# A change to a kernel

A Trainium2 kernel in Tile for eight cores. Each change is traced through the code before it is run; then its result is given, and at the end why.

## The inputs

From the reference program:

~~~python
D_MODEL = 2048
BATCH = 1
SEQ = 256
DEPTH = 1
CHUNK = 64
MEM_LEN = 256
Q_BLOCK = 128
TOKEN_BLOCK = 128
EPS = 1e-6
ROPE_THETA = 10000.0
A_WIDTH = D_MODEL // 2
A_HEADS = 8
A_HEAD_DIM = A_WIDTH // A_HEADS
IDX_HEADS = 16
IDX_DIM = 64
TOP_K_MAX = 256
POOL_WIDTH = D_MODEL // 4
POOL_WINDOWS = (2, 4, 8, 16)
POOL_GROUP = POOL_WIDTH // 4
M_WIDTH = D_MODEL // 4
M_HEADS = 4
M_HEAD_DIM = M_WIDTH // M_HEADS
IN_SPLITS = (A_WIDTH, A_WIDTH, A_WIDTH, IDX_HEADS * IDX_DIM, IDX_DIM, IDX_HEADS, POOL_WIDTH, M_WIDTH)
IN_WIDTH = 3 * A_WIDTH + IDX_HEADS * IDX_DIM + IDX_DIM + IDX_HEADS + POOL_WIDTH + M_WIDTH
MIX_WIDTH = A_WIDTH + POOL_WIDTH + M_WIDTH
PEER_HEADS = 8
N_KEYS = 128
N_EXPERTS = N_KEYS * N_KEYS
PEER_TOPK = 16
PEER_KEY_DIM = 256
kernel_name = 'hybrid_dsa_pool_mem_peer_block'
_drawn_inputs = setup_float32
def setup_float32(seed: int = 0) -> dict:
    key = jax.random.key(0)
    ks = jax.random.split(key, 20)
    f32 = jnp.float32
    def nrm(k, shape, scale):
        return jax.random.normal(k, shape, f32) * scale
    def gain(k, shape):
        return 1.0 + 0.02 * jax.random.normal(k, shape, f32)
    L = DEPTH
    return {
        'x': jax.random.normal(ks[0], (BATCH, SEQ, D_MODEL), f32),
        'mem': jax.random.normal(ks[1], (BATCH, MEM_LEN, D_MODEL), f32),
        'attn_norm_gain': gain(ks[2], (L, D_MODEL)),
        'w_in': nrm(ks[3], (L, D_MODEL, IN_WIDTH), D_MODEL ** -0.5),
        'q_norm_gain': gain(ks[4], (L, A_HEAD_DIM)),
        'k_norm_gain': gain(ks[5], (L, A_HEAD_DIM)),
        'pool_w': nrm(ks[6], (L, len(POOL_WINDOWS), POOL_GROUP, POOL_GROUP), POOL_GROUP ** -0.5),
        'pool_scale': gain(ks[7], (L, POOL_WIDTH)),
        'mem_norm_gain': gain(ks[8], (L, D_MODEL)),
        'w_mem_kv': nrm(ks[9], (L, D_MODEL, 2 * M_WIDTH), D_MODEL ** -0.5),
        'mq_norm_gain': gain(ks[10], (L, M_HEAD_DIM)),
        'mk_norm_gain': gain(ks[11], (L, M_HEAD_DIM)),
        'w_out': nrm(ks[12], (L, MIX_WIDTH, D_MODEL), MIX_WIDTH ** -0.5),
        'ffn_norm_gain': gain(ks[13], (L, D_MODEL)),
        'peer_w_q': nrm(ks[14], (L, D_MODEL, PEER_HEADS * PEER_KEY_DIM), D_MODEL ** -0.5),
        'peer_sub_keys_1': nrm(ks[15], (L, N_KEYS, PEER_KEY_DIM // 2), (PEER_KEY_DIM // 2) ** -0.5),
        'peer_sub_keys_2': nrm(ks[16], (L, N_KEYS, PEER_KEY_DIM // 2), (PEER_KEY_DIM // 2) ** -0.5),
        'peer_u': nrm(ks[17], (L, N_EXPERTS, D_MODEL), D_MODEL ** -0.5),
        'peer_v': nrm(ks[18], (L, N_EXPERTS, D_MODEL), 0.5),
    }
def setup_float32(seed=0):
    import zlib
    import numpy as np
    out = dict(_drawn_inputs(seed))
    spreads = {}
    factors = {'q_norm_gain': 14.053,
     'k_norm_gain': 11.666,
     'mem_norm_gain': 6.411,
     'mq_norm_gain': 6.713,
     'mk_norm_gain': 7.367,
     'pool_scale': 8.0,
     'ffn_norm_gain': 5.012}
    for name, (base, spread) in spreads.items():
        noise = np.random.default_rng([zlib.crc32(name.encode()), seed]).standard_normal(out[name].shape)
        drawn = base * np.exp(spread * noise) if base else spread * noise
        out[name] = jnp.asarray(drawn.astype(out[name].dtype))
    for name, factor in factors.items():
        out[name] = (out[name] * factor).astype(out[name].dtype)
    return out
def setup_inputs():
    return {k: jnp.asarray(v).astype(jnp.bfloat16) for k, v in setup_float32(0).items()}
~~~

## The kernel

This version passes the check below.

~~~python
import numpy as np
import concourse.bass as bass
from concourse import mybir
from concourse.alu_op_type import AluOpType as A
BF = mybir.dt.bfloat16
F16 = mybir.dt.float16
F32 = mybir.dt.float32
U32 = mybir.dt.uint32
AF = mybir.ActivationFunctionType
X = mybir.AxisListType.X
GROUPS = [list(range(8))]
C8 = ("core_a", "core_b", "hbm")
C4 = ("core_a", "core_b")
NEG = -1.0e30
EPS = 1e-6
def input_shard_spec():
    return {
        "w_out": (None, None, C8),
        "w_mem_kv": (None, None, C8),
        "peer_w_q": (None, None, C8),
        "peer_u": (None, C8, None),
        "peer_v": (None, C8, None),
        "ffn_norm_gain": (None, C8),
        "pool_w": (None, C4, None, None),
        "pool_scale": (None, C4),
    }
def _tables():
    pos = np.arange(256, dtype=np.float32)
    def cs(half):
        inv = (np.float32(10000.0) ** (-np.arange(half, dtype=np.float32) / np.float32(half))).astype(np.float32)
        ang = (pos[:, None] * inv[None, :]).astype(np.float32)
        c, s = np.cos(ang), np.sin(ang)
        return np.concatenate([c, c], 1), np.concatenate([-s, s], 1)
    c1, s1 = cs(64)
    c2, s2 = cs(32)
    def tok(t):
        return np.ascontiguousarray(t.reshape(2, 128, -1).transpose(1, 0, 2)).astype(np.float32)
    rope_i = tok(np.concatenate([c2, s2], 1))
    rope_q = tok(np.concatenate([c1, s1], 1))
    band = np.zeros((4, 256, 256), np.float32)
    for g, w in enumerate((2, 4, 8, 16)):
        for t2 in range(256):
            lo = max(t2 + 1 - w, 0)
            band[g, lo:t2 + 1, t2] = 1.0 / (t2 + 1 - lo)
            band[g, t2, t2] -= 1.0
    chunk = np.arange(256) // 64
    causal = np.where(chunk[None, :] <= chunk[:, None], 0.0, NEG).astype(np.float32)
    cm = np.zeros((8, 32, 256), np.float32)
    for c in range(8):
        for tt in range(2):
            cm[c, tt * 16:(tt + 1) * 16] = causal[tt * 128 + c * 16: tt * 128 + (c + 1) * 16]
    ib = np.zeros((8, 128, 24), np.float32)
    ib[:, :, 0:16] = np.arange(16)
    for c in range(8):
        ib[c, :, 16] = 16 * c
        ib[c, :, 17] = c % 2
        ib[c, :, 18] = 1 - c % 2
        ib[c, :, 19] = 1 if c < 4 else 0
        ib[c, :, 20] = 0 if c < 4 else 1
    sel = np.zeros((128, 2, 32), np.float32)
    for p in range(128):
        for j in range(2):
            sel[p, j, j * 16 + p % 16] = 1
    return rope_i, rope_q, band.astype(np.float16), cm, ib, sel
def kernel(tc, ins, outs):
    nc = tc.nc
    out = outs[0]
    ri_np, rq_np, band_np, cm_np, ib_np, sel_np = _tables()
    ri_d = nc.inline_tensor(ri_np, name="ri_tab")
    rq_d = nc.inline_tensor(rq_np, name="rq_tab")
    band_d = nc.inline_tensor(band_np, name="band_tab")
    cm_d = nc.inline_tensor(cm_np, name="cm_tab")
    ib_d = nc.inline_tensor(ib_np, name="ib_tab")
    sel_d = nc.inline_tensor(sel_np, name="sel_tab")
    pid = nc.sync.partition_id()
    pair = pid // 2
    pid_v = nc.vector.partition_id()
    pid_s = nc.scalar.partition_id()
    V, S, P, T = nc.vector, nc.scalar, nc.gpsimd, nc.tensor
    dma = nc.sync.dma_start
    def after(i, j):
        tc.add_manual_dep(i.ins, j.ins.name, mybir.DependencyInfo(mybir.DependencyClass.Sync, mybir.DependencyReason.DATA), reason="pace the DMA queue")
    x = ins["x"][0]
    mem = ins["mem"][0]
    w_in = ins["w_in"][0].rearrange("(k p) c -> p k c", p=128)
    w_mem = ins["w_mem_kv"][0].rearrange("(p k) c -> p k c", p=128)
    w_out = ins["w_out"][0].rearrange("(k p) c -> p k c", p=128)
    w_q = ins["peer_w_q"][0].rearrange("(R m j t) c -> m R j (t c)", R=8, m=8, j=16)
    pu_ = ins["peer_u"][0].rearrange("(a p) d -> p a d", p=128)
    pq_ = ins["peer_u"][0].rearrange("(a b i) (q d) -> a q i b d", b=4, i=32, q=4)
    pv_ = ins["peer_v"][0].rearrange("(a p) d -> p a d", p=128)
    S.preload_act_table_set("natural_log_exp_and_others")
    keep = tc.alloc_tile_pool(name="keep", bufs=1)
    k = keep
    idf = k.tile([128, 128], F32, name="idf")
    P.memset(idf[:], 1.0)
    P.affine_select(out=idf[:], in_=idf[:], pattern=[[-1, 128]], compare_op=A.is_equal, fill=0.0, base=0, channel_multiplier=1)
    idb = k.tile([128, 128], BF, name="idb")
    V.tensor_copy(idb[:], idf[:])
    idh = k.tile([128, 128], F16, name="idh")
    V.tensor_copy(idh[:], idf[:])
    epst = k.tile([128, 1], F32, name="epst")
    V.memset(epst[:], EPS)
    ones = k.tile([128, 1], BF, name="ones")
    V.memset(ones[:], 1.0)
    onesb = k.tile([8, 128], BF, name="onesb")
    V.memset(onesb[:], 1.0)
    onesf = k.tile([128, 128], F32, name="onesf")
    V.memset(onesf[:], 1.0)
    UT = k.tile([128, 16, 2048], BF, name="UT")
    kT = k.tile([128, 2, 128], F32, name="kT")
    x2T = k.tile([128, 2, 256], F32, name="x2T")
    rstd_t = k.tile([128, 2], F32, name="rstd_t")
    fl = k.tile([128, 24], F32, name="fl")
    rbc = k.tile([128, 256], BF, name="rbc")
    gx = k.tile([128, 3, 256], BF, name="gx")
    hn = k.tile([128, 16, 256], BF, name="hn")
    ps = tc.alloc_tile_pool(name="ps", bufs=1, space=bass.MemoryType.PSUM)
    def pA(shape, dt=F32, name="pA"):
        return ps.tile(shape, dt, name=name, tag="A", bufs=4)
    PE, ACT, DVE, POOL = mybir.EngineType.PE, mybir.EngineType.Activation, mybir.EngineType.DVE, mybir.EngineType.Pool
    def pR(shape, dt=F32):
        return ps.tile(shape, dt, name="pR", tag="R", bufs=4)
    e = tc.alloc_tile_pool(name="early", bufs=1)
    def et(shape, dt, name, tag=None, bufs=1):
        return e.tile(shape, dt, name=name, tag=tag or name, bufs=bufs)
    class Exchange:
        def __init__(self, bufs, sems, stream=None):
            self.ctx = tc.collective(replica_groups=GROUPS, shared_outs=bufs, sems=sems, stream=stream)
            self.cc = self.ctx.__enter__()
            self.sems = list(self.cc.sems)
        def send(self, parts, **kw):
            sem = self.sems.pop(0)
            inc = 0
            for dst, src, rp, ra in parts:
                inc += self.cc.remote_dma_broadcast_einops(dst, src, remote_sem=sem, **({"repeat": rp} if rp else {"rearrange": ra}), **kw)
            self.cc.wait_inc(sem, inc, acquire=[p[0] for p in parts])
            if self.ctx:
                self.ctx.__exit__(None, None, None)
                self.ctx = None
        def gather(self, dst, src, pattern, **kw):
            self.send([(dst, src, pattern, None)], **kw)
    rc = et([128, 2, 256], F32, "rc")
    mask = et([128, 2, 256], BF, "mask")
    wz = et([128, 256], BF, "wz")
    V.memset(wz[:], 0.0)
    grow = et([32, 128], BF, "grow")
    V.memset(grow[:], 0.0)
    dma(out=grow[0:16, :], in_=ins["attn_norm_gain"][0].rearrange("(k p) -> k p", p=128))
    pdma = nc.gpsimd.dma_start
    xt = et([128, 2, 2048], BF, "xt", "s")
    wA = et([128, 16, 208], BF, "wA", "wA")
    def load_wA(q4):
        dma(out=wA[:, 4 * q4:4 * q4 + 4, 0:128], in_=w_in[:, 4 * q4:4 * q4 + 4, bass.ds(pid * 128 + 3072, 128)])
        dma(out=wA[:, 4 * q4:4 * q4 + 4, 128:208], in_=w_in[:, 4 * q4:4 * q4 + 4, 4096:4176])
    for q4 in range(4):
        if q4 == 2:
            load_wA(0)
        dma(out=xt[:, :, q4 * 512:q4 * 512 + 512], in_=x.rearrange("(j p) d -> p j d", p=128)[:, :, q4 * 512:q4 * 512 + 512])
    for q4 in range(1, 4):
        load_wA(q4)
    rope_i = et([128, 2, 128], F32, "rope_i")
    dma(out=rope_i[:], in_=ri_d[:, :, :])
    mt = [et([128, 2048], BF, f"m{j}", f"m{j}") for j in range(2)]
    for j in range(2):
        dma(out=mt[j][:], in_=mem[j * 128:(j + 1) * 128, :])
    wM = et([128, 16, 128], BF, "wM")
    dma(out=wM[:], in_=w_mem)
    wk_ = et([128, 16, 128], BF, "wk_", "wk_")
    dma(out=wk_[:], in_=w_in[:, :, bass.ds(pid * 128 + 1024, 128)])
    sel = et([128, 2, 32], F32, "sel")
    pdma(out=sel[:], in_=sel_d[:, :, :])
    dma(out=fl[:], in_=ib_d[bass.ds(pid, 1), :, :].rearrange("o p f -> (o p) f"))
    gmb = et([128, 16], BF, "gmb")
    pdma(out=gmb[:], in_=ins["mem_norm_gain"][0].rearrange("(p k) -> p k", k=16))
    cm = et([32, 256], F32, "cm")
    dma(out=cm[:], in_=cm_d[bass.ds(pid, 1), :, :].rearrange("o p f -> (o p) f"))
    grow2 = et([32, 128], BF, "grow2")
    V.memset(grow2[:], 0.0)
    gf = et([128, 2], BF, "gf")
    pdma(out=gf[:], in_=ins["ffn_norm_gain"][0].rearrange("(p t) -> p t", t=2))
    pdma(out=grow2[2:3, :], in_=ins["pool_scale"][:, :])
    pdma(out=grow2[3:4, :], in_=ins["mq_norm_gain"][:, :])
    pdma(out=grow2[4:5, :], in_=ins["mk_norm_gain"][:, :])
    rope = et([128, 2, 256], F32, "rope")
    dma(out=rope[:], in_=rq_d[:, :, :])
    gb = et([128, 2, 128], BF, "gb")
    for i, nme in enumerate(("q_norm_gain", "k_norm_gain")):
        dma(out=gb[:, i, :], in_=ins[nme][:, :].to_broadcast([128, 128]))
    band = et([128, 2, 256], F16, "band")
    dma(out=band[:], in_=band_d[bass.ds(pair, 1), :, :].rearrange("o (k p) f -> p (o k) f", p=128))
    pw = et([128, 128], BF, "pw")
    dma(out=pw[:], in_=ins["pool_w"][0, 0])
    wD = et([128, 16, 128], BF, "wD")
    ex1 = Exchange([rc[:], mask[:]], 3)
    order_ = tc.manual_schedule(engines={PE, ACT, DVE, POOL})
    order_.__enter__()
    def copy_scaled(dst, src, scale):
        S.activation(dst, src, AF.Copy, scale=scale)
    def fill(n):
        w = pR([128, 256])
        for _ in range(n):
            T.matmul(w[:], wz[:, 0:128], wz[:], start=True, stop=True)
    fill(14)
    gT = et([128, 32], F32, "gT")
    gtp = pR([128, 32], BF)
    T.transpose(gtp[:], grow[:, :], idb[0:32, 0:32])
    V.tensor_copy(gT[:, 0:16], gtp[:, 0:16])
    ss4 = et([128, 2, 2], F32, "ss4")
    junk = et([128, 2, 1024], BF, "junk", "xf")
    def sq_x(j, hf):
        S.activation(junk[:, hf, :], xt[:, j, hf * 1024:hf * 1024 + 1024], AF.Square, accum_out=ss4[:, j, hf:hf + 1])
    xp = et([128, 16, 256], BF, "xp", "xhi")
    whi, wlo = (UT[:, 2 * i:2 * i + 2, :].rearrange("p a b -> p (a b)")[:, 0:3328].rearrange("p (k c) -> p k c", k=16) for i in range(2))
    wfull = UT[:, 4:8, :].rearrange("p a b -> p (a b)").bitcast(F32)[:, 0:3328].rearrange("p (k c) -> p k c", k=16)
    tps = [pA([128, 4, 256], BF) for _ in range(4)]
    def tp_x(q4):
        for kk in range(4):
            c = q4 * 4 + kk
            for j in range(2):
                T.transpose(tps[q4][:, kk, j * 128:(j + 1) * 128], xt[:, j, c * 128:(c + 1) * 128], idb[:])
    zA = [pR([128, 208]) for _ in range(2)]
    def zmm(w, q4, first=False, last=False):
        for kk in range(4):
            c = q4 * 4 + kk
            for j in range(2):
                T.matmul(zA[j][:], xp[:, c, j * 128:(j + 1) * 128], w[:, c, :], start=(first and kk == 0), stop=(last and kk == 3))
    def copy_x(q4, eng):
        eng(xp[:, 4 * q4:4 * q4 + 4, :], tps[q4][:])
    def split_w(q4, n):
        for c in range(4 * q4, 4 * q4 + 4):
            V.tensor_scalar(out=whi[:, c, :], in0=wA[:, c, :], scalar1=gT[:, c:c + 1], scalar2=None, op0=A.mult)
        for c in range(4 * q4, 4 * q4 + 4):
            if c < 4 * q4 + n:
                V.scalar_tensor_tensor(out=wlo[:, c, :], in0=wA[:, c, :], scalar=gT[:, c:c + 1], in1=whi[:, c, :], op0=A.mult, op1=A.subtract)
            else:
                P.tensor_tensor(out=wfull[:, c, :], in0=wA[:, c, :], in1=gT[:, c:c + 1].to_broadcast([128, 208]), op=A.mult)
                P.tensor_tensor(out=wlo[:, c, :], in0=wfull[:, c, :], in1=whi[:, c, :], op=A.subtract)
    for q4 in range(4):
        tp_x(q4)
        fill(3)
    copy_x(0, S.copy)
    copy_x(1, S.copy)
    split_w(0, 2)
    copy_x(2, V.tensor_copy)
    copy_x(3, V.tensor_copy)
    split_w(1, 3)
    split_w(2, 3)
    split_w(3, 3)
    for j, hf in ((0, 0), (1, 0), (0, 1), (1, 1)):
        sq_x(j, hf)
    zmm(whi, 0, True)
    zmm(wlo, 0)
    for q4 in (1, 2):
        zmm(whi, q4)
        zmm(wlo, q4)
    zmm(whi, 3)
    zmm(wlo, 3, last=True)
    fill(9)
    qkT = et([64, 3, 256], F32, "qkT")
    rts = []
    for j in range(2):
        z3 = zA[j][:, 0:192].rearrange("p (h d) -> p h d", h=3)
        c2, sa, sb_ = (rope_i[:, j, a:b].unsqueeze(1).to_broadcast([128, 3, b - a]) for a, b in ((0, 64), (64, 96), (96, 128)))
        r = et([128, 3, 64], F32, "ri", "rq", 2)
        t2 = et([128, 3, 64], F32, "ti", "tq2", 2)
        rts.append(r)
        V.tensor_tensor(out=r[:], in0=z3, in1=c2, op=A.mult)
        V.tensor_tensor(out=t2[:, :, 0:32], in0=z3[:, :, 32:64], in1=sa, op=A.mult)
        V.tensor_tensor(out=t2[:, :, 32:64], in0=z3[:, :, 0:32], in1=sb_, op=A.mult)
        V.tensor_tensor(out=r[:], in0=r[:], in1=t2[:], op=A.add)
    def inverse(ss, nm):
        lnm = et([128, 2], F32, nm + "ln")
        r = et([128, 2], F32, nm + "r")
        S.activation(lnm[:], ss, AF.Ln, scale=1.0 / 2048, bias=epst[:])
        S.activation(r[:], lnm[:], AF.Exp, scale=-0.5)
        return lnm, r
    def block_scale(ss, nm):
        tot = pR([128, 2])
        T.matmul(tot[:], onesf[:], ss, start=True, stop=True)
        sums = et([128, 3], F32, nm + "sum")
        lns = et([128, 1], F32, nm + "lns")
        s = et([128, 1], F32, nm + "s")
        S.activation(sums[:, 0:2], tot[:], AF.Copy, accum_out=sums[:, 2:3])
        S.activation(lns[:], sums[:, 2:3], AF.Ln, scale=1.0 / (256 * 2048), bias=epst[:])
        S.activation(s[:], lns[:], AF.Exp, scale=-0.5)
        return lns, s
    ssx = et([128, 2], F32, "ssx")
    P.tensor_tensor(out=ssx[:], in0=ss4[:, :, 0], in1=ss4[:, :, 1], op=A.add)
    wMg = et([128, 16, 128], F16, "wMg")
    for q4 in range(4):
        sl = slice(4 * q4, 4 * q4 + 4)
        P.tensor_tensor(out=wMg[:, sl, :], in0=wM[:, sl, :], in1=gmb[:, sl].unsqueeze(2).to_broadcast([128, 4, 128]), op=A.mult)
    lnx, rx = inverse(ssx[:], "sx")
    dg = et([128, 2, 128], F32, "dg", "wk")
    for j in range(2):
        copy_scaled(dg[:, j, :], idf[:], rx[:, j:j + 1])
    wi = et([128, 2, 2], F32, "wi")
    for j in range(2):
        S.copy(wi[:, j, :], zA[j][:, bass.ds(pid_s * 2 + 192, 2)])
    for j in range(2):
        tq = pR([64, 3, 128])
        for h in range(2):
            T.transpose(tq[:, h, :], rts[j][:, h, :], idf[:])
        T.matmul(tq[:, 2, :], rts[j][:, 2, :], dg[:, j, :], start=True, stop=True)
        V.tensor_copy(qkT[:, :, j * 128:(j + 1) * 128], tq[:])
        fill(1)
    ssm = et([128, 2], F32, "ssm")
    def sq_mem(j):
        S.activation(UT[:, 14 + j, :], mt[j][:], AF.Square, accum_out=ssm[:, j:j + 1])
    sq_mem(0)
    lnsx, sx = block_scale(ssx[:], "sx")
    fill(6)
    gs = et([128, 16], F32, "gs")
    copy_scaled(gs[:], gT[:, 0:16], sx[:])
    xf = et([128, 16, 256], F16, "xf", "xf")
    def xf_act(c):
        copy_scaled(xf[:, c, :], tps[c // 4][:, c % 4, :], gs[:, c:c + 1])
    def xf_dve(c):
        return V.tensor_scalar(out=xf[:, c, :], in0=tps[c // 4][:, c % 4, :], scalar1=gs[:, c:c + 1], scalar2=None, op0=A.mult)
    def scaled_eps(lnm, lns, nm):
        d = et([128, 2], F32, nm + "d")
        P.tensor_tensor(out=d[:], in0=lnm[:], in1=lns[:].to_broadcast([128, 2]), op=A.subtract)
        rv = et([128, 2], F32, nm + "v")
        S.activation(rv[:], d[:], AF.Exp, scale=-0.5)
        em = et([128, 2], F32, nm + "e")
        S.activation(em[:], d[:], AF.Exp)
        P.tensor_scalar(out=em[:], in0=em[:], scalar1=EPS, scalar2=None, op0=A.mult)
        return em, rv
    spart = et([128, 2, 256], F32, "spart")
    for j in range(2):
        raw = [pR([128, 256]) for _ in range(2)]
        for h in (1, 0):
            T.matmul(raw[h][:], qkT[:, h, j * 128:(j + 1) * 128], qkT[:, 2, :], start=True, stop=True)
        r1 = et([128, 256], F32, "r1", "zs", 2)
        S.activation(r1[:], raw[1][:], AF.Relu)
        V.tensor_scalar(out=spart[:, j, :], in0=raw[0][:], scalar1=0.0, scalar2=wi[:, j, 0:1], op0=A.max, op1=A.mult)
        V.scalar_tensor_tensor(out=spart[:, j, :], in0=r1[:], scalar=wi[:, j, 1:2], in1=spart[:, j, :], op0=A.mult, op1=A.add)
        ex1.send([(rc[:, j, :], spart[:, j, :], None, "R (S p) f -> S (R p) f")])
        for c in (2 * j, 2 * j + 1):
            xf_act(c)
    for c in range(4, 12):
        d = xf_dve(c)
        if c == 8:
            gate = d
    for c in range(12, 16):
        xf_act(c)
    epsx, rvx = scaled_eps(lnx, lnsx, "ex")
    tpm = []
    def tp_m(q4):
        tp = pA([128, 4, 256], BF)
        tpm.append(tp)
        for kk in range(4):
            c = q4 * 4 + kk
            for j in range(2):
                T.transpose(tp[:, kk, j * 128:(j + 1) * 128], mt[j][:].rearrange("t (p k) -> t k p", k=16)[:, c, :], idb[:])
    mf = [et([128, 8, 256], BF, f"mf{i}", t) for i, t in enumerate(("wA", "mf1"))]
    def proj(act, w, between=None, bank=pR):
        z = bank([128, 2, 128])
        for j in range(2):
            if j and between:
                between()
            for c in range(16):
                T.matmul(z[:, j, :], act(c)[:, j * 128:(j + 1) * 128], w[:, c, :], start=(c == 0), stop=(c == 15))
        return z
    def xfc(c):
        return xf[:, c, :]
    def inv_rms(z, em, nm):
        ss = et([128, 2], F32, nm + "ss")
        rs = et([128, 2], F32, nm + "rs")
        for j in range(2):
            jk = et([128, 128], F32, "jk", "jk", 1)
            S.activation(jk[:], z[:, j, :], AF.Square, accum_out=ss[:, j:j + 1])
        for j in range(2):
            S.activation(rs[:, j:j + 1], ss[:, j:j + 1], AF.Ln, scale=1.0 / 128, bias=em[:, j:j + 1])
        S.activation(rs[:], rs[:], AF.Exp, scale=-0.5)
        return rs
    def to_T(src, dst, scale=None, dve=False):
        tq = pR([128, 256], F16)
        for j in range(2):
            T.transpose(tq[:, j * 128:(j + 1) * 128], src[:, j, :], idh[:])
        if dve and scale is None:
            V.tensor_copy(dst, tq[:])
        elif dve:
            V.tensor_scalar(out=dst, in0=tq[:], scalar1=scale, scalar2=None, op0=A.mult)
        elif scale is None:
            S.copy(dst, tq[:])
        else:
            copy_scaled(dst, tq[:], scale)
    SC = 128.0 ** -0.5
    def mf_act(q4):
        S.copy(mf[q4 // 2][:, 4 * (q4 % 2):4 * (q4 % 2) + 4, :], tpm[q4][:])
    def mf_dve(q4):
        V.tensor_copy(mf[q4 // 2][:, 4 * (q4 % 2):4 * (q4 % 2) + 4, :], tpm[q4][:])
    tp_m(0)
    mf_act(0)
    sq_mem(1)
    zk_ = pR([128, 2, 128])
    def k_proj(j, cs):
        for c in cs:
            T.matmul(zk_[:, j, :], xf[:, c, j * 128:(j + 1) * 128], wk_[:, c, :], start=(c == 0), stop=(c == 11))
    seen = [0, 1, 2, 3, 4, 5, 12, 13, 6, 7, 14, 15, 8, 9, 10, 11]
    k_proj(0, seen[:10])
    gtp = pR([128, 32], BF)
    T.transpose(gtp[:], grow2[:, :], idb[0:32, 0:32])
    V.tensor_copy(gT[:, 16:32], gtp[:, 0:16])
    V.tensor_copy(gT[:, 16:18], gf[:])
    tp_m(1)
    mf_dve(1)
    k_proj(0, seen[10:])
    scp = pR([32, 256])
    for j in range(2):
        T.matmul(scp[:], sel[:, j, :], rc[:, j, :], start=(j == 0), stop=(j == 1))
    sc = et([32, 256], F32, "sc")
    arrived = V.tensor_tensor(out=sc[:], in0=scp[:], in1=cm[:], op=A.add)
    for q4 in (2, 3):
        tp_m(q4)
        mf_act(q4)
    k_proj(1, seen)
    wqv = et([128, 2, 16, 128], BF, "wqv", "s")
    wqkv = {"q": wqv[:, 0], "k": wk_[:], "v": wqv[:, 1]}
    dma(out=wqkv["q"], in_=w_in[:, :, bass.ds(pid * 128, 128)])
    chain = []
    chain.append(dma(out=wD[:], in_=w_in[:, :, bass.ds(pair * 128 + 4176 + (pid % 2) * 512, 128)]))
    for hf in range(2):
        chain.append(dma(out=wqkv["v"][:, hf * 8:hf * 8 + 8, :], in_=w_in[:, hf * 8:hf * 8 + 8, bass.ds(pid * 128 + 2048, 128)]))
    wo = et([128, 16, 256], BF, "wo", "xhi")
    for hf in range(2):
        chain.append(dma(out=wo[:, hf * 8:hf * 8 + 8, :], in_=w_out[:, hf * 8:hf * 8 + 8, :]))
    wq = et([128, 8, 512], BF, "wq", "xlo")
    wq_first = [dma(out=wq[:, m, :], in_=w_q[m]) for m in range(2)]
    xc = et([128, 2, 256], BF, "xc")
    chain.append(dma(out=xc[:], in_=x.rearrange("(j p) d -> p j d", p=128)[:, :, bass.ds(pid * 256, 256)]))
    keyn = et([128, 2, 128], BF, "keyn")
    chain.append(dma(out=keyn[:, 0, :], in_=ins["peer_sub_keys_1"][0]))
    chain.append(dma(out=keyn[:, 1, :], in_=ins["peer_sub_keys_2"][0]))
    un = []
    def load_uq(a):
        t = keep.tile([128, 2048], BF, name="un", tag="un", bufs=4)
        un.append(t)
        return [dma(out=t[32 * q:32 * q + 32, :].rearrange("p (b d) -> p b d", b=4), in_=pq_[a, q]) for q in range(4)]
    ropeA = et([128, 2, 2, 128], F32, "ropeA")
    ropeB = et([128, 2, 2, 128], F32, "ropeB")
    def rope_tables(i):
        P.tensor_tensor(out=ropeA[:, i], in0=rope[:, :, 0:128], in1=gb[:, i, :].unsqueeze(1).to_broadcast([128, 2, 128]), op=A.mult)
        P.tensor_tensor(out=ropeB[:, i, :, 0:64], in0=rope[:, :, 128:192], in1=gb[:, i, 64:128].unsqueeze(1).to_broadcast([128, 2, 64]), op=A.mult)
        P.tensor_tensor(out=ropeB[:, i, :, 64:128], in0=rope[:, :, 192:256], in1=gb[:, i, 0:64].unsqueeze(1).to_broadcast([128, 2, 64]), op=A.mult)
    rope_tables(1)
    rope_tables(0)
    rs1 = inv_rms(zk_, epsx, "k")
    zs = et([128, 2, 128], F32, "zs", "zs", 2)
    for j in range(2):
        copy_scaled(zs[:, j, :], zk_[:, j, :], rs1[:, j:j + 1])
    lnm, rvm = inverse(ssm[:], "sm")
    epsn = et([128, 2], F32, "epsn")
    S.activation(epsn[:], lnm[:], AF.Exp)
    P.tensor_scalar(out=epsn[:], in0=epsn[:], scalar1=EPS, scalar2=None, op0=A.mult)
    P.tensor_tensor(out=rvm[:], in0=rvm[:], in1=fl[:, 20:21].to_broadcast([128, 2]), op=A.mult)
    gkf = et([128, 1], F32, "gkf")
    P.tensor_tensor(out=gkf[:], in0=gT[:, 20:21], in1=fl[:, 19:20], op=A.mult)
    kh = et([128, 2, 128], F16, "kh")
    r = et([128, 2, 128], F32, "rq", "rq", 2)
    t2 = et([128, 2, 128], F32, "tq2", "tq2", 2)
    P.tensor_tensor(out=r[:], in0=zs[:], in1=ropeA[:, 1], op=A.mult)
    P.tensor_tensor(out=t2[:, :, 0:64], in0=zs[:, :, 64:128], in1=ropeB[:, 1, :, 0:64], op=A.mult)
    P.tensor_tensor(out=t2[:, :, 64:128], in0=zs[:, :, 0:64], in1=ropeB[:, 1, :, 64:128], op=A.mult)
    P.tensor_tensor(out=kh[:], in0=r[:], in1=t2[:], op=A.add)
    khT = et([128, 256], F16, "khT")
    zM = proj(lambda c: mf[c // 8][:, c % 8, :], wMg, bank=pA)
    kvr = et([128, 8, 256], F16, "kvr", "wk_")
    amr = et([128, 8, 256], BF, "amr", "wA")
    pmr = et([128, 8, 256], BF, "pmr", "mf1")
    plr = et([128, 8, 256], BF, "plr", "m0")
    ex2 = Exchange([kvr[:], plr[:], amr[:], pmr[:]], 4, "b")
    rsk = inv_rms(zM, epsn, "km")
    kn = et([128, 2, 128], F16, "kn")
    vmz = et([128, 2, 128], F16, "vmz")
    for j in range(2):
        copy_scaled(kn[:, j, :], zM[:, j, :], rsk[:, j:j + 1])
    for j in range(2):
        copy_scaled(vmz[:, j, :], zM[:, j, :], rvm[:, j:j + 1])
    kmz = et([128, 256], F16, "kmz")
    kv = et([128, 256], F16, "kv")
    zq_ = proj(xfc, wqkv["q"])
    to_T(kn, kmz[:], gkf[:])
    m8 = et([32, 8], F32, "m8")
    wk = et([32, 256], F32, "wk")
    cur = sc
    for it in range(8):
        d = V.max(out=m8[:], in_=cur[:])
        if it == 1:
            early = d
        if it == 5:
            late = d
        if it < 7:
            V.match_replace(out=wk[:], in_to_replace=m8[:], in_values=cur[:], imm_value=-3.0e38)
            cur = wk
    bias = et([32, 256], BF, "bias")
    chosen = V.tensor_scalar(out=bias[:], in0=sc[:], scalar1=m8[:, 7:8], scalar2=NEG, op0=A.is_lt, op1=A.mult)
    ex1.send([(mask[:, j, :], bias[j * 16:(j + 1) * 16, :], "R p f -> S (R p) f", None) for j in range(2)])
    kv_sum = P.tensor_tensor(out=kv[:], in0=kmz[:], in1=vmz[:].rearrange("p j d -> p (j d)"), op=A.add)
    ex2.gather(kvr[:], kv[:], "R p f -> S p R f")
    class Attend:
        def __init__(self, qTt, kTt, val, rsc, use_mask):
            self.q, self.k, self.v, self.rsc, self.m = qTt, kTt, val, rsc, use_mask
            self.lg, self.pb, self.ex = [], [], []
        def logits(self):
            for j in range(2):
                lg = pR([128, 256])
                self.lg.append(lg)
                T.matmul(lg[:], self.q[:, j * 128:(j + 1) * 128], self.k, start=True, stop=not self.m)
            for j in range(2):
                if self.m:
                    T.matmul(self.lg[j][:], idb[:], mask[:, j, :], start=False, stop=True)
        def exps(self, js=(0, 1)):
            for j in js:
                mx = et([128, 1], F32, "mx", "mx", 4)
                V.tensor_reduce(out=mx[:], in_=self.lg[j][:], axis=X, op=A.max)
                V.tensor_scalar(out=mx[:], in0=mx[:], scalar1=self.rsc[:, j:j + 1], scalar2=-1.0, op0=A.mult, op1=A.mult)
                pe = et([128, 256], BF, "pe", "pe", 4)
                sm = et([128, 1], F32, "sm", "sm", 4)
                S.activation(pe[:], self.lg[j][:], AF.Exp, scale=self.rsc[:, j:j + 1], bias=mx[:], accum_out=sm[:])
                self.ex.append((pe, sm))
        def norms(self, js=(0, 1)):
            for j in js:
                pe, sm = self.ex[j]
                V.reciprocal(sm[:], sm[:])
                pb = et([128, 256], BF, "pb", "pb", 4)
                V.tensor_scalar(out=pb[:], in0=pe[:], scalar1=sm[:], scalar2=None, op0=A.mult)
                self.pb.append(pb)
        def transposed(self):
            self.pT = et([128, 2, 256], BF, "pT", "rq", 2)
            for j in range(2):
                tp = pR([128, 2, 128], BF)
                for kk in range(2):
                    T.transpose(tp[:, kk, :], self.pb[j][:, kk * 128:(kk + 1) * 128], idb[:])
                V.tensor_copy(self.pT[:, :, j * 128:(j + 1) * 128], tp[:])
        def out(self):
            o = pR([128, 256])
            for kk in range(2):
                T.matmul(o[:], self.v[:, kk * 128:(kk + 1) * 128], self.pT[:, kk, :], start=(kk == 0), stop=(kk == 1))
            return o
    qh = et([128, 2, 128], F16, "qh")
    r = et([128, 2, 128], F32, "rq", "rq", 2)
    t2 = et([128, 2, 128], F32, "tq2", "tq2", 2)
    V.tensor_tensor(out=r[:], in0=zq_[:], in1=ropeA[:, 0], op=A.mult)
    V.tensor_tensor(out=t2[:, :, 0:64], in0=zq_[:, :, 64:128], in1=ropeB[:, 0, :, 0:64], op=A.mult)
    V.tensor_tensor(out=t2[:, :, 64:128], in0=zq_[:, :, 0:64], in1=ropeB[:, 0, :, 64:128], op=A.mult)
    V.tensor_tensor(out=qh[:], in0=r[:], in1=t2[:], op=A.add)
    qhT = et([128, 256], F16, "qhT")
    rsq = inv_rms(zq_, epsx, "q")
    P.tensor_scalar(out=rsq[:], in0=rsq[:], scalar1=SC, scalar2=None, op0=A.mult)
    vt = et([128, 2, 128], BF, "vt")
    def d_tile(a):
        V.transpose(UT[:, a, :].bitcast(F32).rearrange("p (m b i) -> p b m i", m=8, b=4), un[a][:].bitcast(F32).rearrange("p (b r m j) -> p b m r j", r=2, m=8, b=4))
    def load_wq(ms):
        return [dma(out=wq[:, m, :], in_=w_q[m]) for m in ms]
    def gated(loads, by):
        for d in loads:
            after(d, by)
    gated(chain[:3], gate)
    gated(chain[3:5], early)
    gated(wq_first, late)
    gated(chain[5:], chosen)
    gated(load_wq(range(2, 8)), chosen)
    zD = proj(xfc, wD, lambda: to_T(kh, khT[:], dve=True), pA)
    ut = et([128, 2, 128], F16, "ut")
    for j in range(2):
        copy_scaled(ut[:, j, :], zD[:, j, :], rvx[:, j:j + 1])
    rsm = inv_rms(zD, epsx, "qm")
    rsmv = et([128, 2], F32, "rsmv")
    irv = et([128, 2], F32, "irv")
    V_d = et([128, 2], F32, "vd")
    P.tensor_tensor(out=V_d[:], in0=lnx[:], in1=lnsx[:].to_broadcast([128, 2]), op=A.subtract)
    S.activation(irv[:], V_d[:], AF.Exp, scale=0.5)
    P.tensor_tensor(out=rsmv[:], in0=rsm[:], in1=irv[:], op=A.mult)
    P.tensor_scalar(out=rsmv[:], in0=rsmv[:], scalar1=SC, scalar2=None, op0=A.mult)
    qmT = et([128, 256], F16, "qmT")
    main = Attend(qhT, khT[:], vt[:].rearrange("p j d -> p (j d)"), rsq, True)
    to_T(qh, qhT[:], dve=True)
    zV = pA([128, 2, 128])
    def v_proj(j, cs):
        for c in cs:
            T.matmul(zV[:, j, :], xf[:, c, j * 128:(j + 1) * 128], wqkv["v"][:, c, :], start=(c == 0), stop=(c == 15))
    v_proj(0, range(8))
    main.logits()
    main.exps()
    v_proj(0, range(8, 16))
    dps = pA([128, 256])
    for j in range(2):
        T.matmul(dps[:], ut[:, j, :], band[:, j, :], start=(j == 0), stop=(j == 1))
    dT = et([128, 256], BF, "dT")
    V.tensor_copy(dT[:], dps[:])
    to_T(ut, qmT[:], gT[:, 19:20], dve=True)
    v_proj(1, range(8))
    pps = pA([128, 256])
    T.matmul(pps[:], pw[:], dT[:], start=True, stop=True)
    v_proj(1, range(8, 16))
    pl = et([128, 256], BF, "pl")
    copy_scaled(pl[:], pps[:], gT[:, 18:19])
    ex2.gather(plr[:], pl[:], "R p f -> S p R f")
    def warm(n):
        w = pA([128, 256])
        for _ in range(n):
            T.matmul(w[:], wz[:, 0:128], wz[:], start=True, stop=True)
    kmT = et([128, 256], F16, "kmT")
    vm = et([128, 256], F16, "vm")
    S.copy(kmT[:], kvr[:, bass.ds(pid_s // 2, 1), :].rearrange("p o f -> p (o f)"))
    S.copy(vm[:], kvr[:, bass.ds(pid_s // 2 + 4, 1), :].rearrange("p o f -> p (o f)"))
    for j in range(2):
        copy_scaled(vt[:, j, :], zV[:, j, :], rvx[:, j:j + 1])
    side = Attend(qmT, kmT[:], vm[:], rsmv, False)
    main.norms()
    main.transposed()
    side.logits()
    o = main.out()
    am = et([128, 256], BF, "am")
    am_copy = S.copy(am[:], o[:])
    ex2.gather(amr[:], am[:], "R p f -> S p R f")
    side.exps()
    hxb = et([128, 16, 256], BF, "hxb", "xf")
    hx = [hxb[:, 8 * ct:8 * ct + 8, :] for ct in range(2)]
    sqrow = et([1, 2, 256], BF, "sqrow", "sc")
    sq8 = et([8, 2, 256], BF, "sq8")
    ex3 = Exchange([hx[ct][:, 4 * q:4 * q + 4, :] for ct in range(2) for q in range(2)] + [sq8[:], gx[:]], 6)
    def mixed(c):
        if c < 8:
            return amr[:, c, :]
        if c < 12:
            return plr[:, 2 * (c - 8), :]
        return pmr[:, 2 * (c - 12) + 1, :]
    z2 = [pA([128, 256]) for _ in range(2)]
    def z2_part(ct, cs):
        for c in cs:
            T.matmul(z2[ct][:], wo[:, c, ct::2], mixed(c), start=False, stop=(c == 15))
    for ct in range(2):
        for j in range(2):
            T.matmul(z2[ct][:, j * 128:(j + 1) * 128], xc[:, j, ct::2], idb[:], start=(j == 0), stop=False)
    for h in range(2):
        tp = pR([128, 128], BF)
        T.transpose(tp[:], keyn[:, h, :], idb[:])
        S.copy(kT[:, h, :], tp[:])
    warm(3)
    side.norms()
    side.transposed()
    z2_part(0, range(8, 12))
    o = side.out()
    pm = et([128, 256], BF, "pm")
    pm_sum = V.tensor_copy(pm[:], o[:])
    ex2.gather(pmr[:], pm[:], "R p f -> S p R f")
    gated(load_uq(0), am_copy)
    gated(load_uq(1), pm_sum)
    z2_part(1, range(8, 12))
    for ct in range(2):
        z2_part(ct, range(8))
    for ct in range(2):
        z2_part(ct, range(12, 16))
    d_tile(0)
    sqp = pR([1, 256])
    for ct in range(2):
        hs = et([128, 256], BF, "hs", "pe", 4)
        V.tensor_scalar(out=hs[:], in0=z2[ct][:], scalar1=gT[:, 16 + ct:17 + ct], scalar2=None, op0=A.mult)
        sq = et([128, 256], BF, "sq", "pb", 4)
        S.activation(sq[:], z2[ct][:], AF.Square)
        T.matmul(sqp[:], ones[:, 0:1], sq[:], start=(ct == 0), stop=(ct == 1))
        for q in range(2):
            ex3.gather(hx[ct][:, 4 * q:4 * q + 4, :], hs[64 * q:64 * q + 64, :], "R (m j) f -> S (R j) m f", sizes={"m": 4})
    for ct in range(2):
        V.tensor_copy(x2T[:, ct, :], z2[ct][:])
    V.tensor_copy(sqrow[:, 0], sqp[:])
    sent = V.scalar_tensor_tensor(out=sqrow[:, 1], in0=sqp[:], scalar=1.0, in1=sqrow[:, 0], op0=A.mult, op1=A.subtract)
    ex3.gather(sq8[:], sqrow[:], "R p h f -> S (R p) h f")
    flow = []
    def paced(d, kb):
        left, n = 768, len(flow)
        while n and left > 0:
            n -= 1
            left -= flow[n][1]
        after(d, flow[n - 1][0] if n else sent)
        flow.append((d, kb))
    def flow_u(a):
        for d in load_uq(a):
            paced(d, 128)
    for a in range(2, 9):
        flow_u(a)
    d_tile(1)
    def hxc(c):
        return hx[c // 8][:, c % 8, :]
    pqT = et([128, 2, 256], F32, "pqT", "rope")
    zp = [pR([128, 256]) for _ in range(2)]
    for cs in (range(4), range(4, 8), range(8, 12), range(12, 16)):
        for h in range(2):
            for c in cs:
                T.matmul(zp[h][:], wq[:, c % 8, c // 8 * 256 + h * 128:c // 8 * 256 + (h + 1) * 128], hxc(c), start=(c == 0), stop=(c == 15))
        if cs[0] != 4:
            continue
        sb = pR([128, 256])
        for h in range(2):
            T.matmul(sb[:], onesb[:], sq8[:, h, :], start=(h == 0), stop=(h == 1))
        st = pR([128, 2])
        for j in range(2):
            for h in range(2):
                T.matmul(st[:, j:j + 1], sq8[:, h, j * 128:(j + 1) * 128], ones[0:8, 0:1], start=(h == 0), stop=(h == 1))
    rl = et([128, 256], F32, "rl", "rope_i")
    S.activation(rl[:], sb[:], AF.Ln, scale=1.0 / 2048, bias=epst[:])
    S.activation(rbc[:], rl[:], AF.Exp, scale=-0.5)
    for h in range(2):
        S.copy(pqT[:, h, :], zp[h][:])
    for eng, i, c0, c1 in ((V, 0, 0, 4), (P, 1, 4, 8), (V, 0, 4, 8), (V, 1, 0, 4)):
        eng.tensor_tensor(out=hn[:, 8 * i + c0:8 * i + c1, :], in0=hx[i][:, c0:c1, :], in1=rbc[:].unsqueeze(1).to_broadcast([128, c1 - c0, 256]), op=A.mult)
    for a in range(2, 8):
        d_tile(a)
    Sk = keep.tile([128, 4, 128], F32, name="Sk")
    zs2 = [pR([128, 2, 128]) for _ in range(2)]
    for h in range(2):
        for j in range(2):
            T.matmul(zs2[j][:, h, :], pqT[:, h, j * 128:(j + 1) * 128], kT[:, h, :], start=True, stop=True)
    for j in range(2):
        S.copy(Sk[:, 2 * j:2 * j + 2, :], zs2[j][:])
    S.activation(rstd_t[:], st[:], AF.Ln, scale=1.0 / 2048, bias=epst[:])
    S.activation(rstd_t[:], rstd_t[:], AF.Exp, scale=-0.5)
    e.release()
    l = tc.alloc_tile_pool(name="late", bufs=1)
    def lt(shape, dt, name, tag=None, bufs=1):
        return l.tile(shape, dt, name=name, tag=tag or name, bufs=bufs)
    Vt = lt([128, 16, 2048], BF, "Vt")
    def flow_v(a):
        paced(dma(out=Vt[:, a, :], in_=pv_[:, a, :]), 512)
    flow_v(0)
    for a in (9, 10, 11):
        flow_u(a)
    for a in range(1, 4):
        flow_v(a)
    flow_u(12)
    TI = 2
    NG = 16 // TI
    io2 = lt([128, 128, TI], BF, "io2")
    P.iota(io2[:], pattern=[[1, 128], [0, TI]], base=0, channel_multiplier=0, allow_small_or_imprecise_dtypes=True)
    io1 = lt([128, 16, TI], BF, "io1")
    P.iota(io1[:], pattern=[[1, 16], [0, TI]], base=0, channel_multiplier=0, allow_small_or_imprecise_dtypes=True)
    vals = lt([128, 4, 16], F32, "vals")
    idx = lt([128, 4, 16], U32, "idx")
    def top16(pairs, values=None):
        ws = []
        for v, i, s in pairs:
            V.max(out=v[:, 0:8], in_=s)
        for v, i, s in pairs:
            w = lt([128, s.shape[-1]], F32, "t16", f"t16_{s.shape[-1]}", len(pairs))
            ws.append(w)
            V.match_replace(out=w[:], in_to_replace=v[:, 0:8], in_values=s, imm_value=-3.0e38)
        for (v, i, s), w in zip(pairs, ws):
            V.max(out=v[:, 8:16], in_=w[:])
        if values:
            values()
        for (v, i, s), w in zip(pairs, ws):
            V.max_index(out=i[:, 0:8], in_max=v[:, 0:8], in_values=s)
            V.max_index(out=i[:, 8:16], in_max=v[:, 8:16], in_values=w[:])
    cand = lt([128, 2, 112], F32, "cand", "cand")
    cv = lt([128, 2, 16], F32, "cv")
    ci = lt([128, 2, 16], U32, "ci")
    def candidates():
        for j in range(2):
            for r0, r1, n, o in ((0, 4, 16, 0), (4, 16, 4, 64)):
                sh = [128, r1 - r0, n]
                P.tensor_tensor(out=cand[:, j, o:o + (r1 - r0) * n].rearrange("p (a b) -> p a b", b=n), in0=vals[:, 2 * j, r0:r1].unsqueeze(2).to_broadcast(sh), in1=vals[:, 2 * j + 1, 0:n].unsqueeze(1).to_broadcast(sh), op=A.add)
    top16([(vals[:, g, :], idx[:, g, :], Sk[:, g, :]) for g in range(4)], candidates)
    XO = lt([128, 3, 2, 16], BF, "XO")
    nm = lt([128, 2], F32, "nm")
    zs_ = lt([128, 2], F32, "zsum")
    eg = lt([128, 2, 16], F32, "eg")
    idf2 = lt([128, 4, 16], BF, "idf2")
    def scale_top():
        for j in range(2):
            P.tensor_scalar(out=nm[:, j:j + 1], in0=cv[:, j, 0:1], scalar1=rstd_t[:, j:j + 1], scalar2=-1.0, op0=A.mult, op1=A.mult)
        P.tensor_copy(idf2[:], idx[:])
    top16([(cv[:, j, :], ci[:, j, :], cand[:, j, :]) for j in range(2)], scale_top)
    idv = idf2[:].rearrange("p (j h) r -> p h j r", h=2)
    ru = lt([128, 4, 32], U32, "ru", "t16_128", 4)
    rw = lt([128, 4, 32], F32, "rw", "t16_128", 4)
    rw4 = lt([128, 32], F32, "rw4")
    rf = lt([128, 2, 32], BF, "rf")
    cif = ci[:].rearrange("p j k -> p (j k)")
    for n, (v, op) in enumerate(((4, A.logical_shift_right), (2, A.logical_shift_right), (12, A.bitwise_and), (3, A.bitwise_and))):
        V.tensor_scalar(out=ru[:, n], in0=cif, scalar1=v, scalar2=None, op0=op)
    V.tensor_copy(rw[:], ru[:])
    V.scalar_tensor_tensor(out=rf[:, 0], in0=rw[:, 1], scalar=-12.0, in1=rw[:, 0], op0=A.add, op1=A.max)
    V.scalar_tensor_tensor(out=rw4[:], in0=rw[:, 1], scalar=16.0, in1=rw[:, 2], op0=A.is_lt, op1=A.mult)
    V.tensor_tensor(out=rf[:, 1], in0=rw4[:], in1=rw[:, 3], op=A.add)
    d_tile(8)
    eq = lt([128, 64, 16], BF, "eq", "cand")
    V.tensor_tensor(out=eq[:], in0=rf[:].rearrange("p h k -> p (h k)").unsqueeze(2).to_broadcast([128, 64, 16]), in1=io1[:, :, 0].unsqueeze(1).to_broadcast([128, 64, 16]), op=A.is_equal)
    for h in range(2):
        eq4 = eq[:, h * 32:h * 32 + 32, :].rearrange("p (j k) r -> p j k r", j=2)
        P.tensor_tensor(out=eq4, in0=eq4, in1=idv[:, h].unsqueeze(2).to_broadcast([128, 2, 16, 16]), op=A.mult)
    d_tile(9)
    flow_u(13)
    d_tile(10)
    flow_u(14)
    with nc.allow_low_precision("one non-zero integer below 128 per sum"):
        V.tensor_reduce(out=XO[:, 0:2].rearrange("p h j k -> p (h j k)"), in_=eq[:], axis=X, op=A.add)
    def gate_values():
        for j in range(2):
            S.activation(eg[:, j, :], cv[:, j, :], AF.Exp, bias=nm[:, j:j + 1], scale=rstd_t[:, j:j + 1], accum_out=zs_[:, j:j + 1])
        V.reciprocal(zs_[:], zs_[:])
        for j in range(2):
            P.tensor_scalar(out=XO[:, 2, j, :], in0=eg[:, j, :], scalar1=zs_[:, j:j + 1], scalar2=None, op0=A.mult)
    Hg = lt([128, 16, 256], BF, "Hg")
    Gt = lt([128, 16, 256], BF, "Gt")
    O1 = lt([128, 256 // TI, 16, TI], BF, "O1")
    gxf = lt([128, 16], F32, "gxf")
    gx0 = lt([128, 256], BF, "gx0")
    O2s = {}
    def exchange_choices():
        xos = lt([16, 3, 256], BF, "xos", "cand")
        xop = pA([16, 3, 256], BF)
        for a in (0, 1, 2):
            for j in range(2):
                T.transpose(xop[:, a, j * 128:(j + 1) * 128], XO[:, a, j, :], idb[:])
        ready = S.copy(xos[:], xop[:])
        ex3.gather(gx[:], xos[:], "R k a t -> S (R k) a t")
        d = dma(out=Vt[:, 4, :], in_=pv_[:, 4, :])
        after(d, ready)
        flow.append((d, 512))
        flow_u(15)
        for a in range(5, 16):
            flow_v(a)
    def tg(ap, g0, g1, n):
        return ap[:, g0 * TI:g1 * TI].rearrange("p (g t) -> p g t", t=TI).unsqueeze(2).to_broadcast([128, g1 - g0, n, TI])
    HG = 128 // TI
    def make_o1(j):
        o = O1[:, HG * j:HG * j + HG]
        V.tensor_tensor(out=o, in0=io1[:].unsqueeze(1).to_broadcast([128, HG, 16, TI]), in1=tg(gx0, HG * j, HG * j + HG, 16), op=A.is_equal)
        if j:
            gate_o1(j, range(4))
    def gate_o1(j, us, eng=P):
        for u in us:
            g0 = HG * j + HG // 4 * u
            o = O1[:, g0:g0 + HG // 4]
            eng.tensor_tensor(out=o, in0=o, in1=tg(gx[:, 2, :], g0, g0 + HG // 4, 16), op=A.mult)
    def o2_difference(u):
        un_o2(u)
        P.tensor_tensor(out=O2s[u], in0=io2[:].unsqueeze(1).to_broadcast([128, NG, 128, TI]), in1=tg(gx[:, 1, :], u * NG, (u + 1) * NG, 128), op=A.subtract)
    def o2_one_hot(u):
        S.activation(O2s[u], O2s[u], AF.Relu, scale=-1.0, bias=1.0)
    def o2_tokens(u, ts):
        for t in ts:
            S.activation(O2s[u][:, t // TI, :, t % TI], io2[:, :, 0], AF.Abs, scale=-1.0, bias=gxf[:, t:t + 1])
    def un_o2(u):
        O2s[u] = keep.tile([128, 2048], BF, name="un", tag="un", bufs=4)[:].rearrange("p (g b t) -> p g b t", g=NG, t=TI)
    def make_o2(u):
        if u == 3:
            un_o2(u)
        else:
            O2s[u] = lt([128, NG, 128, TI], BF, "O2", "O2", 3)[:]
        V.tensor_tensor(out=O2s[u], in0=io2[:].unsqueeze(1).to_broadcast([128, NG, 128, TI]), in1=tg(gx[:, 1, :], u * NG, (u + 1) * NG, 128), op=A.is_equal)
    def gates(u):
        g = pA([128, 32, 16])
        for t in range(32):
            tt = u * 32 + t
            T.matmul(g[:, t, :], O2s[tt // 16][:, (t % 16) // TI, :, t % TI], O1[:, tt // TI, :, tt % TI], start=True, stop=True)
        S.copy(Gt[:, :, u * 32:u * 32 + 32], g[:].rearrange("p t a -> p a t"))
    def experts(a, z=None, cs=range(16)):
        z = z or pR([128, 256])
        for c in cs:
            w = UT[:, a, :].rearrange("p (m e t) -> p t m e", m=8, t=2)[:, c // 8, c % 8]
            T.matmul(z[:], w, hn[:, c, :], start=(c == 0), stop=(c == 15))
        return z
    def gelu(a, z):
        S.activation(Hg[:, a, :], z[:], AF.Gelu)
    AT = Hg
    def weigh(j, a4):
        sl = (slice(None), slice(4 * a4, 4 * a4 + 4), slice(128 * j, 128 * j + 128))
        V.tensor_tensor(out=AT[sl], in0=Hg[sl], in1=Gt[sl], op=A.mult)
    def step(a):
        gelu(a, experts(a))
    for a in range(6):
        step(a)
    gate_values()
    for a in range(6, 9):
        step(a)
    d_tile(11)
    step(9)
    exchange_choices()
    for a in (12, 13, 14):
        d_tile(a)
    un_o2(6)
    P.tensor_copy(gxf[:], gx[:, 1, 96:112])
    o2_difference(7)
    V.tensor_scalar(out=gx0[:], in0=gx[:, 0, :], scalar1=fl[:, 16:17], scalar2=None, op0=A.subtract)
    make_o1(0)
    step(10)
    o2_tokens(6, range(8))
    gate_o1(0, range(4))
    for u in range(4):
        make_o2(u)
    d_tile(15)
    V.tensor_scalar(out=O2s[7], in0=O2s[7], scalar1=0.0, scalar2=None, op0=A.is_equal)
    step(11)
    o2_tokens(6, range(8, 16))
    step(12)
    o2_one_hot(6)
    step(13)
    gates(0)
    for u in (4, 5):
        make_o2(u)
    step(14)
    gates(1)
    z15 = experts(15, None, range(8))
    gates(3)
    gates(2)
    gelu(15, experts(15, z15, range(8, 16)))
    for a4 in range(4):
        weigh(0, a4)
    flat = UT[:].rearrange("p a b -> p (a b)")
    used = [0]
    def spot(w):
        a = flat[:, used[0]:used[0] + 8 * w].rearrange("p (r f) -> p r f", r=8)
        used[0] += 8 * w
        return a
    def words(w):
        return spot(2 * w).rearrange("p r f -> p (r f)").bitcast(F32)
    turned = words(64).rearrange("p (j b i t) -> p j b i t", j=2, b=4, t=2)
    x2t = words(64).rearrange("p (j c) -> p j c", j=2)
    for ct in range(2):
        V.transpose(turned[:, :, :, :, ct], x2T[:, ct, :].rearrange("p (j b i) -> p j b i", j=2, b=4))
    for a in range(4):
        for b in range(4):
            dma(out=x2t[32 * b:32 * b + 32, :, 64 * a:64 * a + 64], in_=turned[32 * a:32 * a + 32, :, b].rearrange("p j i t -> p j (i t)"))
    make_o1(1)
    def more_gates(u):
        gates(u)
        if u == 7:
            for a4 in range(4):
                weigh(1, a4)
    for u in range(8, 16):
        make_o2(u)
    behind = {5: 4, 8: 5, 11: 6, 14: 7}
    ov = out[0].rearrange("(j p) (r f) -> p j r f", p=128, r=8)
    pieces = [(0, [(0, 64), (64, 64), (128, 64), (192, 64)]), (1, [(0, 64)]), (1, [(64, 64)]), (1, [(128, 64)]), (1, [(192, 32)]), (1, [(224, 32)])]
    widths = [sum(c[1] for c in cols) for _, cols in pieces]
    yin, yrs, fins = ([spot(w) for w in widths] for _ in range(3))
    own = lt([128, 8], F32, "own")
    V.tensor_scalar(out=own[:], in0=fl[:, 0:8], scalar1=16.0, scalar2=fl[:, 16:17], op0=A.mult, op1=A.is_equal)
    x2m = words(32).rearrange("p (r f) -> p r f", r=8)
    V.tensor_tensor(out=x2m, in0=own[:].unsqueeze(2).to_broadcast([128, 8, 32]), in1=x2t[:, 1, 224:256].unsqueeze(1).to_broadcast([128, 8, 32]), op=A.mult)
    ex4 = Exchange([t for w in zip(yrs, fins) for t in w], 2 * len(pieces))
    last = len(pieces) - 1
    def finish(n):
        j, cols = pieces[n]
        w, c0 = widths[n], cols[0][0]
        ys = lt([128, w], F32, "ys", "cand")
        yo = lt([128, w], BF, "yo", "yo", 2)
        parts = yrs[n].rearrange("p r f -> p f r")
        if n == last:
            with nc.allow_low_precision("the output's own precision"):
                V.tensor_reduce(out=yo[:], in_=parts, axis=X, op=A.add)
        else:
            V.tensor_reduce(out=ys[:], in_=parts, axis=X, op=A.add)
            V.tensor_tensor(out=yo[:], in0=ys[:], in1=x2t[:, j, c0:c0 + w], op=A.add)
        ex4.gather(fins[n], yo[:], "R p f -> S p R f")
        dma(out=ov[:, j, :, c0:c0 + w], in_=fins[n])
    for n, (j, cols) in enumerate(pieces):
        c0 = cols[0][0]
        bank = pA if n else pR
        zy = [bank([128, 8, wd]) for _, wd in cols]
        for a in range(16):
            for z, (f0, wd) in zip(zy, cols):
                rhs = Vt[:, a, :].rearrange("p (s f) -> p s f", s=8)[:, :, f0:f0 + wd]
                T.matmul(z[:], AT[:, a, j * 128:(j + 1) * 128], rhs, start=(a == 0), stop=(a == 15))
            if n == 0 and a in behind:
                more_gates(behind[a])
        for z, (f0, wd) in zip(zy, cols):
            if n == last:
                V.tensor_tensor(out=yin[n], in0=z[:], in1=x2m, op=A.add)
            else:
                S.copy(yin[n][:, :, f0 - c0:f0 - c0 + wd], z[:])
        ex4.send([(yrs[n], yin[n], None, "R p S f -> S p R f")])
        if n:
            finish(n - 1)
    finish(last)
    order_.__exit__(None, None, None)
    l.release()
    ps.release()
    keep.release()
~~~

## The check

Each version is built for the chip and then run in the instruction-level simulator with its race detector on. The run must end, and the outputs must be finite and agree with the reference within bounds. A version can fail by a data race, a semaphore race, a deadlock, NaN or inf, wrong values, a read of memory that it has not written, or a refusal by the build. The simulator fills memory that was never written with NaN and refuses most reads of bytes that still belong to an earlier tile. Tile gives a tile its slot at its first write; tiles of one tag take their slots in the order in which the code first writes them, while other ready work may be reordered; a deadlock over slots is found when the kernel is built. The race detector takes semaphore waits and drains, with what follows from them, as order. Queue order serves between TensorE's matmuls and transposes, except in the row-tile case below; on another engine it does not order a compute instruction's write after an earlier compute instruction's read, whatever the distance. It also counts as data races, when nothing orders them, two engines on one PSUM bank and 32-partition quadrant, reads included; two matmuls from different row tiles of one tiling mode into one bank and quadrant; and two Pool instructions in which different Q7 cores both read or both write the same 16 partitions, the cores being counted from each operand's start partition. A wait on an engine's compute instruction covers its earlier compute instructions. Most reads of SBUF or PSUM bytes last written under another tensor's name are refused, padding included.

## Change 1, to the kernel above

~~~diff
--- before.py
+++ after.py
@@ -236,21 +236,19 @@
             else:
                 P.tensor_tensor(out=wfull[:, c, :], in0=wA[:, c, :], in1=gT[:, c:c + 1].to_broadcast([128, 208]), op=A.mult)
                 P.tensor_tensor(out=wlo[:, c, :], in0=wfull[:, c, :], in1=whi[:, c, :], op=A.subtract)
+    for q4 in range(2):
+        tp_x(q4)
+        fill(3 - 2 * q4)
     for q4 in range(4):
-        tp_x(q4)
-        fill(3)
-    copy_x(0, S.copy)
-    copy_x(1, S.copy)
-    split_w(0, 2)
-    copy_x(2, V.tensor_copy)
-    copy_x(3, V.tensor_copy)
-    split_w(1, 3)
-    split_w(2, 3)
-    split_w(3, 3)
+        copy_x(q4, S.copy)
+    for q4, n in enumerate((2, 2, 2, 4)):
+        split_w(q4, n)
+    zmm(whi, 0, True)
+    tp_x(2)
+    tp_x(3)
+    zmm(wlo, 0)
     for j, hf in ((0, 0), (1, 0), (0, 1), (1, 1)):
         sq_x(j, hf)
-    zmm(whi, 0, True)
-    zmm(wlo, 0)
     for q4 in (1, 2):
         zmm(whi, q4)
         zmm(wlo, q4)
~~~

### Trace

1. The diff in order.
   - The transpose loop becomes `for q4 in range(2)`, with `fill(3 - 2 * q4)`: PE, `tps[0]` and `tps[1]` (PSUM tag "A"), fill tiles on tag "R".
   - The four copies become `copy_x(q4, S.copy)` in a loop over four: ACT, `tps[0..3]` to `xp`. Copies 2 and 3 move from DVE to ACT.
   - `split_w` takes n = 2, 2, 2, 4 in place of 2, 3, 3, 3: DVE and Pool, `whi`, `wlo`, `wfull`.
   - `zmm(whi, 0, True)` moves up; `tp_x(2)` and `tp_x(3)` now follow it; `zmm(wlo, 0)` follows those: PE, `zA`, `tps[2]`, `tps[3]`.
   - The `sq_x` loop now follows `zmm(wlo, 0)` in the text: ACT, `junk`, `ss4`.

2. Fills. Trips q4 = 0 and 1 give `fill(3)` and `fill(1)`. Each `fill` takes one `pR([128, 256])` and issues 3 or 1 matmuls with `start=True, stop=True` from `wz`, which `V.memset(wz[:], 0.0)` wrote. Two fills in the loop replace four, so two fewer "R" tiles are requested there. Could the rotation of four R slots stall on `zA`? `zA` is two R tiles held through the projection and up to the `wi` copies. The tiles first written after `zA`, such as the `fill(9)` tile and the `tot` and `tq` tiles, are unchanged. Before `zA`, each fill tile has no reader and is released after its matmuls. The rotation has two free slots as before, so this closes.

3. Weight split. For q4 = 0, c = 0 and 1 go to DVE, 2 and 3 to Pool. For q4 = 1, Pool takes 6 and 7; for q4 = 2, 10 and 11; for q4 = 3, `c < 16` holds for 12 to 15, so Pool takes none. Is every `wlo[:, c, :]` written? Each c takes exactly one branch, and the Pool branch writes `wfull[:, c, :]` before reading it. Both branches read `whi[:, c, :]`, produced by the first loop of the same call. The `wfull` view has 16 columns of 208 fp32, so c = 6 and c = 10 lie inside it. Both Pool operands are in SBUF, which suits the rule that Pool cannot touch PSUM. All 16 chunks are covered, so nothing fails here.

4. Engine for the copies. `S.copy(xp[:, 8:12, :], tps[2][:])` has a PSUM source of BF and an SBUF destination of BF. The Trainium skill's PSUM page lets ScalarE read PSUM at any dtype that is aligned to its element size, so the move from DVE to ACT is legal in itself. The tile `[128, 4, 256]` of 2-byte elements is 2048 bytes, one bank. Legality closes; who writes the source is the next matter.

5. Who writes `tps[q4]` before each copy? The tiles come from `tps = [pA([128, 4, 256], BF) for _ in range(4)]`, which only names them; the slot comes at the first write. The sole writer is `T.transpose(tps[q4][:, kk, j * 128:(j + 1) * 128], ...)` in `tp_x`. The code as it is traced:
   - `tp_x(0)`: 8 transposes, `tps[0]` fully written (kk 0..3, j 0..1, 4 × 256 columns).
   - `tp_x(1)`: the same for `tps[1]`.
   - `copy_x(0, S.copy)`: reads `tps[0]`, written.
   - `copy_x(1, S.copy)`: reads `tps[1]`, written.
   - `copy_x(2, S.copy)`: reads `tps[2]`. No `tp_x(2)` has been issued yet.
   - `copy_x(3, S.copy)`: reads `tps[3]`. No `tp_x(3)` has been issued yet.
   - `split_w` four times, then `zmm(whi, 0, True)`, and only now `tp_x(2)` and `tp_x(3)`.

6. Could the scheduler move the transposes in front of the copies, so that the reads see them? Dependencies come from the access history in the order traced. At copy 2 the history of `tps[2]` holds no write, so there is no read-after-write edge. When `tp_x(2)` is traced, it meets the earlier read and gets a write-after-read edge instead, pointing from the copy to the transpose. The pass also runs inside `tc.manual_schedule(engines={PE, ACT, DVE, POOL})`, entered before these lines, which names both ACT and PE. So a transpose of chunk group 2 is ordered after the copy that should consume it, on every schedule. The suspicion does not close.

7. Does anything else fill those bytes under that name? "A" tiles created before this point are only the four of `tps`; `tpm`, `zM` and the others come later. `fill` uses tag "R". Neither `tps[2]` nor `tps[3]` has been written by any instruction, and no bank has been handed to them at the time of the read. The copies would take unwritten PSUM, which the simulator holds as NaN and refuses as a read of memory never written. If it were let through, `xp[:, 8:16, :]` would feed `zmm(whi, 2)` and the rest, and so `zA`, the indexer scores and the mask.

8. Could the failure surface as a cycle over slots instead? Copy 2 reads a tile whose slot arrives with its first write; `tp_x(2)` has its write-after-read edge on copy 2, and the ACT queue holds it in front. A builder that made the read wait for a slot would see a circular wait. The printed lines do not show how the builder treats a read of a tile without a slot, so this, and a refusal by a builder check, stay possible forms of the same fault.

9. Remaining places. `zmm(whi, 0, True)` uses `start=True` at kk = 0 of each `zA[j]`, whose banks are separate from `tps`; `tp_x(2)` and `tp_x(3)` between it and `zmm(wlo, 0)` write other banks, so the open accumulation keeps its has-written bits. The Trainium skill's PSUM page makes that clear per bank and quadrant. `sq_x` reads `xt` and writes `junk` and `ss4`; `junk` shares tag "xf", and `xf` is first written later, as before. Its ACT position is still behind the copies. These close.

10. Weighing. The only fault found is the read of `tps[2]` and `tps[3]` by `copy_x(2, S.copy)` and `copy_x(3, S.copy)` ahead of every write to them. It does not depend on timing, since the edge between the pair runs the wrong way. A data race is unlikely because that edge does order the two accesses. The forecast is failure as a read of unwritten memory, with a slot deadlock or a build refusal as less likely forms.

Verdict before the run: it reads memory that it has not written, or goes out of bounds (chance of passing: 3 in 100).

### Result

The version read memory that it had not written, or went out of bounds.

~~~text
concourse.bass_interp.WorkerFailure: Worker process crashed during simulation: 1 (exit code 1), 2 (exit code 1), 3 (exit code 1), 4 (exit code 1), 5 (exit code 1), 6 (exit code 1), 7 (exit code 1), 8 (exit code 1)
Worker 1 raised RuntimeError: Attempt to read data for psum tensor pA_217 (id: 5) accessed memory that's uninitialized
(The other workers' errors are in this exception's `raised`, and on stderr.)
~~~

## Why change 1 failed

Another version passed the same check. Against the failing version:

~~~diff
--- before.py
+++ after.py
@@ -220,11 +220,10 @@
             for j in range(2):
                 T.transpose(tps[q4][:, kk, j * 128:(j + 1) * 128], xt[:, j, c * 128:(c + 1) * 128], idb[:])
     zA = [pR([128, 208]) for _ in range(2)]
-    def zmm(w, q4, first=False, last=False):
-        for kk in range(4):
-            c = q4 * 4 + kk
+    def zmm(w, cs, first=False, last=False):
+        for i, c in enumerate(cs):
             for j in range(2):
-                T.matmul(zA[j][:], xp[:, c, j * 128:(j + 1) * 128], w[:, c, :], start=(first and kk == 0), stop=(last and kk == 3))
+                T.matmul(zA[j][:], xp[:, c, j * 128:(j + 1) * 128], w[:, c, :], start=(first and i == 0), stop=(last and i == len(cs) - 1))
     def copy_x(q4, eng):
         eng(xp[:, 4 * q4:4 * q4 + 4, :], tps[q4][:])
     def split_w(q4, n):
@@ -239,21 +238,25 @@
     for q4 in range(2):
         tp_x(q4)
         fill(3 - 2 * q4)
-    for q4 in range(4):
-        copy_x(q4, S.copy)
-    for q4, n in enumerate((2, 2, 2, 4)):
-        split_w(q4, n)
-    zmm(whi, 0, True)
+    copy_x(0, S.copy)
+    copy_x(1, S.copy)
+    split_w(0, 2)
+    zmm(whi, range(4), True)
     tp_x(2)
     tp_x(3)
-    zmm(wlo, 0)
+    copy_x(2, S.copy)
+    copy_x(3, S.copy)
+    for q4, n in ((1, 2), (2, 2), (3, 4)):
+        split_w(q4, n)
     for j, hf in ((0, 0), (1, 0), (0, 1), (1, 1)):
         sq_x(j, hf)
-    for q4 in (1, 2):
-        zmm(whi, q4)
-        zmm(wlo, q4)
-    zmm(whi, 3)
-    zmm(wlo, 3, last=True)
+    zmm(wlo, range(4))
+    zmm(whi, range(4, 8))
+    zmm(wlo, range(4, 7))
+    zmm(whi, range(8, 12))
+    zmm(wlo, (7, 8, 9))
+    zmm(whi, range(12, 16))
+    zmm(wlo, (10, 12, 13, 14, 11, 15), last=True)
     fill(9)
     qkT = et([64, 3, 256], F32, "qkT")
     rts = []
~~~

In change 1, `for q4 in range(4): copy_x(q4, S.copy)` is traced while only `tp_x(0)` and `tp_x(1)` have been traced. `copy_x(2, S.copy)` and `copy_x(3, S.copy)` read `tps[2]` and `tps[3]`, whose only writer, `T.transpose(tps[q4][...])`, comes later in `tp_x(2)` and `tp_x(3)`. Dependencies follow the order in which accesses are traced, so each of these copies gets no edge from a transpose, and the later transpose is held behind the copy instead. The read meets PSUM that nothing wrote, and the simulator stops with "Attempt to read data for psum tensor pA_217 ... accessed memory that's uninitialized". All eight workers crash. The name `pA_217` fits the `pA` tiles of `tps`; likely it is `tps[2]`, the first such read.

The repair places `copy_x(2, S.copy)` and `copy_x(3, S.copy)` after `tp_x(2)` and `tp_x(3)`. That is a cure: the copies now follow their producer. The rule comes from the code, the dependency order and the message.

A chip would be harmed too (not run): the Trainium skill's PSUM page says that data persists from earlier kernels and that the first kernel in a fresh process reads zeros, so `xp[:, 8:16, :]` would hold stale values or zeros, and `zA` and everything derived from it would be wrong.

The trace in hindsight. The forecast was right, by the right cause. Step 5 decided it by listing the copies against the transposes; step 6 fixed the direction of the edge. On recount step 2 holds: two fills replace four in the loop, and the two free slots remain. Step 9 holds as well. Step 7's conclusion, a read of unwritten PSUM, stands. The result settles step 8: neither a slot deadlock nor a build refusal came first. Step 8 rested on builder behaviour that is not printed, and said so.

To carry over. When a change splits a loop of producers on one tile list and moves part of it later, check for each index that every consumer still stands after its own producer in the traced order.
